# A change to a kernel

A Trainium2 kernel in Tile for eight cores. Each change is traced through the code before it is run; then its result is given, and at the end why.

## The inputs

From the reference program:

~~~python
D_MODEL = 1024
BATCH = 1
SEQ = 2048
DEPTH = 1
CHUNK = 64
Q_BLOCK = 128
EPS = 1e-6
MLA_HEADS = 8
QK_NOPE_DIM = 64
QK_ROPE_DIM = 32
V_HEAD_DIM = 128
Q_LORA_RANK = 384
KV_LORA_RANK = 256
MLA_WIDTH = MLA_HEADS * V_HEAD_DIM
ROPE_THETA = 10000.0
GMLP_GROUPS = 8
GMLP_GROUP_DIM = 128
GMLP_WIDTH = GMLP_GROUPS * GMLP_GROUP_DIM
SPATIAL_BLOCK = 128
D_MIX = MLA_WIDTH + GMLP_WIDTH
IN_SPLITS = (
    Q_LORA_RANK,
    KV_LORA_RANK,
    QK_ROPE_DIM,
    MLA_WIDTH,
    GMLP_WIDTH,
    GMLP_WIDTH,
    GMLP_WIDTH,
)
D_IN = sum(IN_SPLITS)
kernel_name = "hybrid_gmlp_mla_parallel_heads"
_first_inputs = setup_float32
_narrow_inputs = setup_float32
~~~

The reference program's inputs, by name, type and shape, before any split over the cores:

~~~text
x: bfloat16 [1, 2048, 1024]
norm_in_g: bfloat16 [1024]
w_in: bfloat16 [1024, 4768]
q_norm_g: bfloat16 [384]
w_uq: bfloat16 [384, 768]
kv_norm_g: bfloat16 [256]
w_ukv: bfloat16 [256, 1536]
gmlp_ln_g: bfloat16 [1024]
gmlp_ln_b: bfloat16 [1024]
w_spatial: bfloat16 [8, 128, 128]
b_spatial: bfloat16 [8, 128]
out_norm_mla_g: bfloat16 [1024]
out_norm_gmlp_g: bfloat16 [1024]
w_out: bfloat16 [2048, 1024]
final_norm_g: bfloat16 [1024]
~~~

## The kernel

This version passes the check below.

~~~python
import math
import numpy as np
import concourse.bass as bass
from concourse import mybir
from concourse.masks import make_identity
from concourse.libnrt import (
    PhysicalAddress,
    get_dma_mask_from_physical,
    logical_to_physical_core_id,
)
F32 = mybir.dt.float32
F16 = mybir.dt.float16
BF16 = mybir.dt.bfloat16
ACTF = mybir.ActivationFunctionType
ALU = mybir.AluOpType
AX = mybir.AxisListType
D = 1024
SEQ = 2048
EPS = 1e-6
C_KR = 640
C_GM = 672
C_U = 1696
C_V = 2720
C_GG = 3744
F1 = 772
KA = 116
GROUPS = [list(range(8))]
POOL = mybir.EngineType.Pool
SP = mybir.EngineType.SP
def input_shard_spec():
    return {"x": (None, ("core_a", "core_b", "hbm"), None)}
def _angles():
    pos = np.arange(SEQ, dtype=np.float32)
    inv = (np.float32(10000.0) ** (-np.arange(0, 32, 2, dtype=np.float32) / np.float32(32))).astype(np.float32)
    ang = (pos[:, None] * inv[None, :]).astype(np.float32)
    return np.cos(ang), np.sin(ang)
def _rope_cols():
    c, s = _angles()
    t = np.ones((128, SEQ), np.float32)
    t[64:80], t[80:96] = c.T, c.T
    t[96:112], t[112:128] = -s.T, s.T
    return (t * np.float32(1.0 / math.sqrt(96.0))).astype(np.float32)
def _rope_rows():
    c, s = _angles()
    return np.concatenate([c, c, -s, s], axis=1).astype(np.float32)
def _mask_rows():
    t = np.zeros((8, 32, 512), np.float16)
    for i in range(16):
        r, o = i // 2, (i % 2) * 128
        t[r, 4 + i, o:o + 64] = -60000.0
        t[r, 4 + i, 256 + o + 64:256 + o + 128] = 60000.0
    t[:, 0:4, 256:512] = 1.0
    return t
def _peer(arm, to):
    first = arm.logical - arm.logical % 8
    phys = logical_to_physical_core_id(first + to, arm.node_id_4 & 1, trn_type="TRN2")
    pa = PhysicalAddress.from_phys(phys)
    mask = get_dma_mask_from_physical(arm.pa.phys, phys)
    return pa, mask
def kernel(tc, ins, outs):
    nc = tc.nc
    from contextlib import ExitStack
    rope_d = nc.inline_tensor(_rope_cols(), name="rope_c")
    rope2_d = nc.inline_tensor(_rope_rows(), name="rope_r")
    mask_d = nc.inline_tensor(_mask_rows(), name="mask_r")
    x_d = ins["x"].rearrange("o s d -> (o s) d")
    out_d = outs[0].rearrange("o s d -> (o s) d")
    win_d = ins["w_in"].rearrange("(c p) n -> p c n", p=128)
    wuq_d = ins["w_uq"].rearrange("(c p) n -> p c n", p=128)
    wukv_d = ins["w_ukv"].rearrange("(c p) n -> p c n", p=128)
    wout_d = ins["w_out"].rearrange("(c p) n -> p c n", p=128)
    def row(nm):
        return ins[nm].rearrange("(o n) -> o n", o=1)
    st = ExitStack()
    with st:
        sb = st.enter_context(tc.sbuf_pool(name="sb", bufs=1))
        ps = st.enter_context(tc.psum_pool(name="ps", bufs=1))
        BUFS = {"mm": 2, "s": 4, "o": 2}
        def psum(tag, shape, dt, name):
            return ps.tile(shape, dt, tag=tag, bufs=BUFS[tag], name=name)
        def rot(tag, bufs, shape, dt, name):
            return sb.tile(shape, dt, tag=tag, bufs=bufs, name=name)
        def behind(inst, prev):
            tc.add_manual_dep(inst.ins, prev.ins.name,
                              mybir.DependencyInfo(mybir.DependencyClass.NoSync, mybir.DependencyReason.SCHED_ONLY),
                              reason="issue order")
            return inst
        mhalf = sb.tile([128, 2], F32, name="mhalf")
        nc.gpsimd.memset(mhalf[:], -0.5)
        warm = sb.tile([128, 2], F32, name="warm")
        nc.gpsimd.memset(warm[:], 1.0)
        warm2 = sb.tile([128, 2], F32, name="warm2")
        nc.gpsimd.tensor_tensor(out=warm2[:], in0=warm[:], in1=mhalf[:], op=ALU.pow)
        warm3 = sb.tile([128, 2], F32, name="warm3")
        nc.scalar.activation(out=warm3[:], in_=warm[:], func=ACTF.Gelu)
        xt = sb.tile([128, 2, D], BF16, name="xt")
        nc.sync.dma_start(out=xt[:, 0, :], in_=x_d[0:128, :])
        grow = sb.tile([8, 128], BF16, name="grow")
        nc.scalar.dma_start(out=grow[:], in_=ins["norm_in_g"].rearrange("(c p) -> c p", p=128))
        gin = sb.tile([128, 8], F32, name="gin")
        nc.sync.dma_start(out=xt[:, 1, :], in_=x_d[128:256, :])
        idt = sb.tile([128, 128], F16, name="idt")
        make_identity(nc, idt[:])
        heat = sb.tile([128, 512], BF16, name="heat")
        nc.vector.memset(heat[:], 0.0)
        for i in range(10):
            hp_ = psum("mm", [128, 512], F32, "heat_ps")
            hm = nc.tensor.matmul(hp_[:], lhsT=heat[:, 0:128], rhs=heat[:], start=True, stop=True)
            if i > 5:
                behind(hm, gmm)
            if i == 5:
                gps = psum("o", [128, 8], F32, "gps")
                gmm = behind(nc.tensor.matmul(gps[:], lhsT=grow[:], rhs=idt[0:8, 0:8], start=True, stop=True), hm)
        w_lat = rot("w_lat", 1, [128, 8, C_GM], BF16, "w_lat")
        for c0, c1 in ((384, C_GM), (0, 384)):
            for j in range(2):
                nc.sync.dma_start(out=w_lat[:, 4 * j:4 * j + 4, c0:c1], in_=win_d[:, 4 * j:4 * j + 4, c0:c1])
        gL = sb.tile([128, 640], BF16, name="gL")
        nc.sync.dma_start(out=gL[:, 0:384], in_=row("q_norm_g").broadcast_to([128, 384]))
        nc.sync.dma_start(out=gL[:, 384:640], in_=row("kv_norm_g").broadcast_to([128, 256]))
        wukv = rot("p6", 3, [128, 2, 8, 192], BF16, "wukv")
        nc.sync.dma_start(out=wukv[:].rearrange("p c h d -> p c (h d)"), in_=wukv_d)
        wuq = rot("p6", 3, [128, 3, 768], BF16, "wuq")
        nc.sync.dma_start(out=wuq[:], in_=wuq_d)
        pid = nc.gpsimd.partition_id()
        rope = sb.tile([128, 256], F32, name="rope")
        rope2 = sb.tile([128, 2, 64], F32, name="rope2")
        nc.gpsimd.dma_start(out=rope2[:], in_=rope2_d[bass.ds(pid * 256, 256), :].rearrange("(b p) f -> p b f", p=128))
        rope_ld = nc.gpsimd.dma_start(out=rope[:], in_=rope_d[:, bass.ds(pid * 256, 256)])
        def load_cols(tag, name, c0, q=nc.sync, prev=None):
            t = rot(tag, 2, [128, 8, 1024], BF16, name)
            for j in range(2):
                d = q.dma_start(out=t[:, :, j * 512:(j + 1) * 512],
                                in_=win_d[:, :, c0 + j * 512:c0 + (j + 1) * 512])
                if prev is not None:
                    behind(d, prev)
            return t
        gr = sb.tile([32, 128], BF16, name="gr")
        nc.vector.memset(gr[:], 0.0)
        for i, nm in enumerate(("out_norm_mla_g", "out_norm_gmlp_g")):
            nc.sync.dma_start(out=gr[8 * i:8 * i + 8, :], in_=ins[nm].rearrange("(c p) -> c p", p=128))
        w_v = load_cols("wa", "w_v", C_V)
        w_u = rot("wa", 2, [128, 8, 1024], BF16, "w_u")
        nc.sync.dma_start(out=w_u[:, :, 0:512], in_=win_d[:, :, C_U:C_U + 512])
        snd1 = rot("snd1", 1, [128, 8, F1], F16, "snd1")
        rcv1 = sb.tile([128, 8, F1], F16, name="rcv1")
        oneh = sb.tile([128, 4], F32, name="oneh")
        ones1 = sb.tile([128, 1], BF16, name="ones1")
        latn = [sb.tile([128, 768], F16, name=f"latn{i}") for i in range(2)]
        negm = [sb.tile([128, 128], F16, name=f"negm{i}") for i in range(4)]
        for i in range(2):
            nc.vector.memset(latn[i][:, 640:768], 0.0)
        nc.vector.memset(snd1[:, :, 512 + 128:512 + 130], 1.0)
        nc.vector.memset(snd1[:, :, 512 + 258:512 + 260], 1.0)
        nc.vector.tensor_copy(out=oneh[:], in_=idt[:, 96:100])
        nc.vector.memset(ones1[:], 1.0)
        for i in range(4):
            nc.vector.memset(negm[i][:], 0.0)
        idb = sb.tile([128, 128], BF16, name="idb")
        nc.vector.tensor_copy(out=idb[:], in_=idt[:])
        def rsqrt(name, ms, n, prev=None, more=None, eng=nc.gpsimd):
            r_ = sb.tile([128, 2], F32, name=name)
            t_ = rot("rs_t", 4, [128, 2], F32, name + "_t")
            plus = eng.tensor_scalar(out=t_[:, 0:n], in0=ms, scalar1=EPS if more is None else more,
                                     scalar2=None if more is None else EPS, op0=ALU.add,
                                     **({} if more is None else {"op1": ALU.add}))
            inst = nc.gpsimd.tensor_tensor(out=r_[:, 0:n], in0=t_[:, 0:n], in1=mhalf[:, 0:n], op=ALU.pow)
            if prev is not None:
                behind(inst if eng is nc.vector else plus, prev)
            return r_, inst
        yT = sb.tile([128, 8, 256], F16, name="yT")
        sqd = sb.tile([128, 1024], BF16, name="sqd")
        x_pow = None
        for rb in range(2):
            ssx = sb.tile([128, 2], F32, name=f"ssx{rb}")
            nc.scalar.activation(out=sqd[:, 0:512], in_=xt[:, rb, 0:512], func=ACTF.Square, accum_out=ssx[:, 0:1],
                                 scale=1.0 / 32.0)
            nc.vector.scalar_tensor_tensor(out=sqd[:, 512:1024], in0=xt[:, rb, 512:1024], scalar=1.0 / 1024,
                                           in1=xt[:, rb, 512:1024], op0=ALU.mult, op1=ALU.mult, accum_out=ssx[:, 1:2])
            rx, x_pow = rsqrt(f"rx{rb}", ssx[:, 0:1], 1, x_pow, more=ssx[:, 1:2], eng=nc.vector)
            xn = rot("x2", 4, [128, D], F16, f"xn{rb}")
            xs = nc.vector.tensor_scalar(out=xn[:], in0=xt[:, rb, :], scalar1=rx[:, 0:1], scalar2=None, op0=ALU.mult)
            if rb == 0:
                behind(nc.vector.tensor_copy(out=gin[:], in_=gps[:]), xs)
            for c0, c1 in ((0, 5), (5, 8)):
                tp = psum("s", [128, c1 - c0, 128], F16, "xT_ps")
                for c in range(c0, c1):
                    nc.tensor.transpose(tp[:, c - c0, :], xn[:, c * 128:(c + 1) * 128], idt[:])
                dst = yT[:, c0:c1, rb * 128:(rb + 1) * 128]
                if c0 == 0:
                    nc.vector.tensor_tensor(out=dst, in0=tp[:], in1=gin[:, c0:c1].unsqueeze(2).broadcast_to([128, c1, 128]),
                                            op=ALU.mult)
                else:
                    for c in range(c0, c1):
                        nc.scalar.activation(out=dst[:, c - c0, :], in_=tp[:, c - c0, :], func=ACTF.Copy,
                                             scale=gin[:, c:c + 1])
        behind(rope_ld, x_pow)
        mrow = sb.tile([128, 512], F16, name="mrow")
        behind(nc.gpsimd.dma_start(out=mrow[96:128, :], in_=mask_d[bass.ds(pid, 1), :, :].rearrange("o p f -> (o p) f")),
               rope_ld)
        latT = sb.tile([128, 6, 256], F16, name="latT")
        wqa = rot("p6", 3, [128, 3, 8, 128], BF16, "wqa")
        wq4 = wuq[:].rearrange("p c (h d) -> p c h d", h=8)
        wkk = sb.tile([128, 2, 8, 64], BF16, name="wkk")
        lps = {}
        lat_mm = {}
        sslat = {}
        def lat_proj(part, rb, prev=None):
            c0, c1 = (384, 672) if part == "k" else (0, 384)
            lp = lps[part, rb] = psum("mm" if part == "k" else "s", [128, c1 - c0], F32, f"lps_{part}{rb}")
            for c in range(8):
                mm = nc.tensor.matmul(lp[:], lhsT=yT[:, c, rb * 128:(rb + 1) * 128], rhs=w_lat[:, c, c0:c1],
                                      start=(c == 0), stop=(c == 7))
                if prev is not None:
                    behind(mm, prev)
            lat_mm[part, rb] = mm
        def lat_stat(part, rb, prev=None):
            n = 256 if part == "k" else 384
            ss = sslat[part, rb] = sb.tile([128, 1], F32, name=f"ss_{part}{rb}")
            sq = nc.scalar.activation(out=sqd[:, 0:n], in_=lps[part, rb][:, 0:n], func=ACTF.Square, accum_out=ss[:],
                                      scale=1.0 / math.sqrt(n))
            if prev is not None:
                behind(sq, prev)
        def lat_k(rb):
            lps_k, ln_ = lps["k", rb], latn[rb]
            kr = rot("kr", 2, [128, 2, 32], F32, "kr")
            nc.vector.tensor_tensor(out=kr[:, 0, :], in0=lps_k[:, 256:288], in1=rope2[:, rb, 0:32], op=ALU.mult)
            nc.vector.tensor_tensor(out=kr[:, 1, 0:16], in0=lps_k[:, 272:288], in1=rope2[:, rb, 32:48], op=ALU.mult)
            nc.vector.tensor_tensor(out=kr[:, 1, 16:32], in0=lps_k[:, 256:272], in1=rope2[:, rb, 48:64], op=ALU.mult)
            nc.vector.tensor_tensor(out=ln_[:, 704:736], in0=kr[:, 0, :], in1=kr[:, 1, :], op=ALU.add)
            rl, pw = rsqrt(f"rk{rb}", sslat["k", rb][:], 1, x_pow)
            done = nc.vector.scalar_tensor_tensor(out=ln_[:, 384:640], in0=lps_k[:, 0:256], scalar=rl[:, 0:1],
                                                  in1=gL[:, 384:640], op0=ALU.mult, op1=ALU.mult)
            ktp = psum("o", [128, 3, 128], F16, "ktp")
            for c in range(3):
                tr = behind(nc.tensor.transpose(ktp[:, c, :], ln_[:, 384 + c * 128:512 + c * 128], idt[:]),
                            lat_mm["q", rb])
            cp = nc.scalar.copy(out=latT[:, 3:6, rb * 128:(rb + 1) * 128], in_=ktp[:])
            return pw, done, tr, cp
        lat_proj("k", 0)
        lat_proj("k", 1)
        lat_proj("q", 0)
        lat_stat("k", 0)
        lat_stat("k", 1)
        x_pow, lat_done, tr, cp = lat_k(0)
        lat_proj("q", 1, tr)
        lat_stat("q", 0, cp)
        x_pow, lat_done, tr, cp = lat_k(1)
        lat_stat("q", 1)
        behind(nc.vector.tensor_copy(out=wkk[:].rearrange("p c h d -> p (c h) d"),
                                     in_=wukv[:, :, :, 0:64].rearrange("p c h d -> p (c h) d")), lat_done)
        for rb in range(1):
            for j in range(2):
                vps = psum("mm", [128, 4, 128], F32, "vps")
                for c in range(2):
                    nc.tensor.matmul(vps[:], lhsT=latT[:, 3 + c, rb * 128:(rb + 1) * 128],
                                     rhs=wukv[:, c, 4 * j:4 * j + 4, 64:192], start=(c == 0), stop=(c == 1))
                nc.scalar.copy(out=snd1[:, 4 * j:4 * j + 4, 512 + rb * 130:512 + rb * 130 + 128], in_=vps[:])
        for rb in range(2):
            tok = slice(rb * 128, (rb + 1) * 128)
            ln_ = latn[rb]
            rl, x_pow = rsqrt(f"rq{rb}", sslat["q", rb][:], 1, x_pow)
            lat_done = nc.vector.scalar_tensor_tensor(out=ln_[:, 0:384], in0=lps["q", rb][:], scalar=rl[:, 0:1],
                                                      in1=gL[:, 0:384], op0=ALU.mult, op1=ALU.mult)
            qtp = psum("s", [128, 3, 128], F16, "qtp")
            for c in range(3):
                nc.tensor.transpose(qtp[:, c, :], ln_[:, c * 128:(c + 1) * 128], idt[:])
            nc.vector.tensor_copy(out=latT[:, 0:3, tok], in_=qtp[:])
            if rb == 0:
                behind(nc.vector.tensor_copy(out=wqa[:, :, :, 0:96], in_=wq4[:]), lat_done)
        for rb in range(1, 2):
            for j in range(2):
                vps = psum("mm", [128, 4, 128], F32, "vps")
                for c in range(2):
                    nc.tensor.matmul(vps[:], lhsT=latT[:, 3 + c, rb * 128:(rb + 1) * 128],
                                     rhs=wukv[:, c, 4 * j:4 * j + 4, 64:192], start=(c == 0), stop=(c == 1))
                nc.scalar.copy(out=snd1[:, 4 * j:4 * j + 4, 512 + rb * 130:512 + rb * 130 + 128], in_=vps[:])
        behind(nc.gpsimd.tensor_copy(out=wqa[:, :, :, 96:112], in_=wq4[:, :, :, 80:96]), x_pow)
        behind(nc.gpsimd.tensor_copy(out=wqa[:, :, :, 112:128], in_=wq4[:, :, :, 64:80]), x_pow)
        kro = behind(nc.gpsimd.tensor_copy(out=snd1[64:96, :, 256:512],
                                           in_=latT[64:96, 5, :].unsqueeze(1).broadcast_to([32, 8, 256])), x_pow)
        mro = behind(nc.gpsimd.tensor_copy(out=snd1[96:128, :, 256:512],
                                           in_=mrow[96:128, 256:512].unsqueeze(1).broadcast_to([32, 8, 256])), kro)
        for hp in range(4):
            kps = psum("o", [128, 256], F32, "kps")
            for c in range(2):
                nc.tensor.matmul(kps[:], lhsT=wkk[:, c, 2 * hp:2 * hp + 2, :].rearrange("p h d -> p (h d)"),
                                 rhs=latT[:, 3 + c, :], start=(c == 0), stop=(c == 1))
            nc.scalar.copy(out=snd1[0:64, 2 * hp, 256:512], in_=kps[0:64, :])
            nc.scalar.copy(out=snd1[0:64, 2 * hp + 1, 256:512], in_=kps[64:128, :])
        for hp in range(4):
            qps = psum("s", [128, 2, 256], F32, "qps")
            for j in range(2):
                for c in range(3):
                    q_mm = nc.tensor.matmul(qps[:, j, :], lhsT=wqa[:, c, 2 * hp + j, :], rhs=latT[:, c, :],
                                            start=(c == 0), stop=(c == 2))
            hs = slice(2 * hp, 2 * hp + 2)
            nc.vector.tensor_tensor(out=snd1[:, hs, 0:256], in0=qps[:],
                                    in1=rope[:].unsqueeze(1).broadcast_to([128, 2, 256]), op=ALU.mult)
            nc.vector.tensor_tensor(out=snd1[64:96, hs, 0:256], in0=snd1[64:96, hs, 0:256],
                                    in1=snd1[96:128, hs, 0:256], op=ALU.add)
            (nc.vector if hp == 3 else nc.gpsimd).tensor_copy(
                out=snd1[96:128, hs, 0:256], in_=mrow[96:128, 0:256].unsqueeze(1).broadcast_to([32, 2, 256]))
        with tc.collective(replica_groups=GROUPS, shared_outs=[rcv1[:]], sems=1) as cc:
            (recv,) = cc.sems
            inc = cc.remote_dma_broadcast_einops(rcv1[:], snd1[:], remote_sem=recv, rearrange="R p S f -> S p R f")
            cc.wait_inc(recv, inc, acquire=[rcv1[:]])
            sent = cc.last_trigger
        behind(nc.gpsimd.dma_start(out=w_u[:, :, 512:1024], in_=win_d[:, :, C_U + 512:C_U + 1024]), sent)
        w_gg = load_cols("wb", "w_gg", C_GG, nc.gpsimd, sent)
        lng = sb.tile([128, 1024], BF16, name="lng")
        behind(nc.gpsimd.dma_start(out=lng[:], in_=row("gmlp_ln_g").broadcast_to([128, 1024])), sent)
        lnb = sb.tile([128, 1024], BF16, name="lnb")
        behind(nc.gpsimd.dma_start(out=lnb[:], in_=row("gmlp_ln_b").broadcast_to([128, 1024])), sent)
        w_gm = load_cols("wb", "w_gm", C_GM, nc.gpsimd, sent)
        wsp = sb.tile([128, 8, 128], BF16, name="wsp")
        behind(nc.gpsimd.dma_start(out=wsp[:], in_=ins["w_spatial"].rearrange("g t s -> t g s")), sent)
        bsp = sb.tile([128, 1024], BF16, name="bsp")
        behind(nc.gpsimd.dma_start(out=bsp[:], in_=ins["b_spatial"].rearrange("(o g) n -> o (g n)", o=1).broadcast_to([128, 1024])), sent)
        fin = rot("gB", 1, [128, 1024], BF16, "fin")
        behind(nc.gpsimd.dma_start(out=fin[:], in_=row("final_norm_g").broadcast_to([128, 1024])), sent)
        gT_ps = psum("o", [128, 32], BF16, "gT_ps")
        nc.tensor.transpose(gT_ps[:], gr[:], idb[0:32, 0:32])
        gT = sb.tile([128, 32], F32, name="gT")
        nc.vector.tensor_copy(out=gT[:], in_=gT_ps[:])
        OM_G, OG_G = 0, 8
        def gcol(base, c):
            return gT[:, base + c:base + c + 1]
        vh = sb.tile([128, 2, 1024], F16, name="vh")
        for rb in range(2):
            vg = rot("vg", 2, [128, 1024], F16, "vg")
            bst = rot("bst", 2, [128, 2, 6], F32, "bst")
            for j in range(2):
                vp = psum("mm", [128, 512], F32, "vp")
                for c in range(8):
                    mm = nc.tensor.matmul(vp[:], lhsT=yT[:, c, rb * 128:(rb + 1) * 128],
                                          rhs=w_v[:, c, j * 512:(j + 1) * 512], start=(c == 0), stop=(c == 7))
                    if rb == 0 and j == 0:
                        behind(mm, q_mm)
                nc.scalar.activation(out=vg[:, j * 512:(j + 1) * 512], in_=vp[:], func=ACTF.Gelu)
                nc.vector.bn_stats(out=bst[:, j, :], in_=vg[:, j * 512:(j + 1) * 512])
            mv = rot("mv", 2, [128, 2], F32, "mv")
            nc.vector.bn_aggr(out=mv[:], in_=bst[:])
            rv, _ = rsqrt(f"rv{rb}", mv[:, 1:2], 1)
            nc.vector.tensor_scalar(out=vh[:, rb, :], in0=vg[:], scalar1=mv[:, 0:1], scalar2=rv[:, 0:1],
                                    op0=ALU.subtract, op1=ALU.mult)
        uT = sb.tile([128, 8, 256], BF16, name="uT")
        sgm = sb.tile([128, 8, 256], BF16, name="sgm")
        sgg = sb.tile([128, 8, 256], BF16, name="sgg")
        def gate_unit(w_, dst, fn, base, fp):
            up = psum("mm", [128, 2, 256], F32, "up")
            for j in range(2):
                f = fp * 2 + j
                for c in range(8):
                    nc.tensor.matmul(up[:, j, :], lhsT=w_[:, c, f * 128:(f + 1) * 128], rhs=yT[:, c, :],
                                     start=(c == 0), stop=(c == 7))
            if fn is None:
                th = sb.tile([128, 2, 256], F32, name="th")
                nc.scalar.activation(out=th[:], in_=up[:], func=ACTF.Tanh, scale=0.5)
                nc.vector.scalar_tensor_tensor(out=dst[:, 2 * fp:2 * fp + 2, :], in0=th[:], scalar=1.0, in1=up[:],
                                               op0=ALU.add, op1=ALU.mult)
                for j in range(2):
                    f = fp * 2 + j
                    nc.vector.tensor_scalar(out=dst[:, f, :], in0=dst[:, f, :], scalar1=gcol(base, f), scalar2=0.5,
                                            op0=ALU.mult, op1=ALU.mult)
                return None
            act = nc.scalar.activation(out=dst[:, 2 * fp:2 * fp + 2, :], in_=up[:], func=fn)
            if base is not None:
                for j in range(2):
                    f = fp * 2 + j
                    if base == OG_G:
                        nc.gpsimd.tensor_tensor(out=dst[:, f, :], in0=dst[:, f, :],
                                                in1=gcol(base, f).broadcast_to([128, 256]), op=ALU.mult)
                    else:
                        act = nc.scalar.activation(out=dst[:, f, :], in_=dst[:, f, :], func=ACTF.Copy, scale=gcol(base, f))
            return act
        def qsl(p1, qb):
            return rcv1[0:p1, qb // 2, (qb % 2) * 128:(qb % 2) * 128 + 128]
        def ksl(p1, kb):
            return rcv1[0:p1, kb // 2, 256 + (kb % 2) * 128:256 + (kb % 2) * 128 + 128]
        def vsl(kb):
            return rcv1[:, kb // 2, 512 + (kb % 2) * 130:512 + (kb % 2) * 130 + 129]
        nrm = [0]
        def row_max(qb):
            slot = nrm[0] % 4
            ng = negm[nrm[0] // 4]
            nrm[0] += 1
            nk = qb + 1
            nch = (nk + 3) // 4
            mst = rot("mst", 4, [128, 4], F32, "mst")
            for ch in range(nch):
                k0, k1 = ch * 4, min(nk, ch * 4 + 4)
                sp = psum("s", [128, 4, 128], F32, "sp")
                kk = k0
                while kk < k1:
                    if kk + 2 <= k1:
                        n2 = (k1 - kk) // 2
                        rhs = rcv1[0:KA, kk // 2:kk // 2 + n2, 256:512].rearrange("p r (b k) -> p r b k", b=2)
                        nc.tensor.matmul(sp[:, kk - k0:kk - k0 + 2 * n2, :], lhsT=qsl(KA, qb), rhs=rhs,
                                         start=True, stop=True, skip_group_check=True)
                        kk += 2 * n2
                    else:
                        nc.tensor.matmul(sp[:, kk - k0, :], lhsT=qsl(KA, qb), rhs=ksl(KA, kk),
                                         start=True, stop=True, skip_group_check=True)
                        kk += 1
                if nch == 1:
                    nc.vector.tensor_reduce(out=ng[:, 96 + slot:97 + slot], in_=sp[:, 0:k1 - k0, :], axis=AX.XY,
                                            op=ALU.max, negate=True)
                else:
                    nc.vector.tensor_reduce(out=mst[:, ch:ch + 1], in_=sp[:, 0:k1 - k0, :], axis=AX.XY, op=ALU.max)
            if nch > 1:
                nc.vector.tensor_reduce(out=ng[:, 96 + slot:97 + slot], in_=mst[:, 0:nch], axis=AX.X, op=ALU.max,
                                        negate=True)
        def spread_max(grp):
            mt = psum("o", [128, 128], F16, "mt")
            nc.tensor.transpose(mt[:], negm[grp][:], idt[:])
            for i, qb in enumerate(order[4 * grp:4 * grp + 4]):
                nc.scalar.activation(out=rcv1[96:100, qb // 2, (qb % 2) * 128:(qb % 2) * 128 + 128], in_=mt[96:100, :],
                                     func=ACTF.Copy, scale=oneh[96:100, i:i + 1])
        def scores(qb):
            nk = qb + 1
            pT = rot("p6", 3, [128, 16, 128], F16, "pT")
            for ch in range((nk + 3) // 4):
                k0, k1 = ch * 4, min(nk, ch * 4 + 4)
                stp = psum("s", [128, 4, 128], F32, "stp")
                for kb in range(k0, k1):
                    nc.tensor.matmul(stp[:, kb - k0, :], lhsT=ksl(KA, kb), rhs=qsl(KA, qb), start=True, stop=True)
                nc.scalar.activation(out=pT[:, k0:k1, :], in_=stp[:, 0:k1 - k0, :], func=ACTF.Exp)
            return pT
        def values(qb, pT, dst):
            nk = qb + 1
            op_ = psum("o", [128, 129], F32, "o_ps")
            for kb in range(nk):
                nc.tensor.matmul(op_[:], lhsT=pT[:, kb, :], rhs=vsl(kb), start=(kb == 0), stop=(kb == nk - 1))
            rc = rot("rc", 4, [128, 1], F32, "rc")
            nc.vector.reciprocal(out=rc[:], in_=op_[:, 128:129])
            nc.vector.tensor_scalar(out=dst, in0=op_[:, 0:128], scalar1=rc[:], scalar2=None, op0=ALU.mult)
        wsT = sb.tile([128, 8, 128], BF16, name="wsT")
        def spatial():
            wsp_ps = psum("o", [128, 8, 128], BF16, "wsp_ps")
            for g in range(8):
                nc.tensor.transpose(wsp_ps[:, g, :], wsp[:, g, :], idb[:])
            nc.vector.tensor_copy(out=wsT[:], in_=wsp_ps[:])
            nc.vector.memset(wsT[64:128, :, 0:64], 0.0)
            for op, gl in ((ALU.mult, lng), (ALU.add, lnb)):
                for rb in range(2):
                    nc.gpsimd.tensor_tensor(out=vh[:, rb, :], in0=vh[:, rb, :], in1=gl[:], op=op)
        HALF = [[15, 13, 11, 9, 7, 5, 3, 1], [14, 12, 10, 8, 6, 4, 2, 0]]
        ROWS = [1, 0]
        order = HALF[0] + HALF[1]
        units = [(w_u, uT, ACTF.Gelu, None, fp) for fp in range(4)]
        units += [(w_gg, sgg, ACTF.Silu, OG_G, fp) for fp in range(4)]
        units += [(w_gm, sgm, ACTF.Silu if fp < 3 else None, OM_G, fp) for fp in range(4)]
        todo = list(order)
        def one_max():
            row_max(todo.pop(0))
            if nrm[0] in (4, 8, 16):
                spread_max(nrm[0] // 4 - 1)
        for i, u in enumerate(units):
            if i == 11:
                warm4 = sb.tile([128, 2], F32, name="warm4")
                behind(nc.scalar.activation(out=warm4[:], in_=warm[:], func=ACTF.Exp), act)
            act = gate_unit(*u)
            if i == 9:
                spatial()
            for _ in range(0 if i < 1 else 2 if i == 4 else 1):
                one_max()
        w_og = rot("wa", 2, [128, 8, 1024], BF16, "w_og")
        w_om = rot("wa", 2, [128, 8, 1024], BF16, "w_om")
        for j in range(2):
            nc.sync.dma_start(out=w_og[:, j * 4:(j + 1) * 4, :], in_=wout_d[:, 8 + j * 4:8 + (j + 1) * 4, :])
        for j in range(2):
            nc.sync.dma_start(out=w_om[:, j * 4:(j + 1) * 4, :], in_=wout_d[:, j * 4:(j + 1) * 4, :])
        t1 = sb.tile([128, 8, 256], BF16, name="t1")
        sq1 = sb.tile([128, 8, 256], BF16, name="sq1")
        bT = sb.tile([128, 8, 256], BF16, name="bT")
        acc = rot("w_lat", 1, [128, 2, 1024], F32, "acc")
        def mix(g):
            mp = psum("mm", [128, 2, 128], F32, "mp")
            for rb in range(2):
                nc.tensor.matmul(mp[:, rb, :], lhsT=vh[:, rb, g * 128:(g + 1) * 128], rhs=wsT[:, g, :],
                                 start=True, stop=True)
            m1 = rot("m1", 2, [128, 256], BF16, "m1")
            nc.vector.tensor_tensor(out=m1[:].rearrange("p (r t) -> p r t", r=2), in0=mp[:],
                                    in1=bsp[:, g * 128:(g + 1) * 128].unsqueeze(1).broadcast_to([128, 2, 128]),
                                    op=ALU.add)
            nc.vector.tensor_tensor(out=t1[:, g, :], in0=m1[:], in1=uT[:, g, :], op=ALU.mult)
            nc.gpsimd.tensor_tensor(out=sq1[:, g, :], in0=t1[:, g, :], in1=t1[:, g, :], op=ALU.mult)
            nc.vector.tensor_tensor(out=bT[:, g, :], in0=t1[:, g, :], in1=sgg[:, g, :], op=ALU.mult)
        rgs = []
        def gmlp_norm():
            ssg = psum("mm", [128, 2], F32, "ssg")
            for rb in range(2):
                for g in range(8):
                    nc.tensor.matmul(ssg[:, rb:rb + 1], lhsT=sq1[:, g, rb * 128:(rb + 1) * 128], rhs=ones1[:],
                                     start=(g == 0), stop=(g == 7))
            msg = sb.tile([128, 2], F32, name="msg")
            nc.vector.tensor_scalar(out=msg[:], in0=ssg[:], scalar1=1.0 / 1024, scalar2=None, op0=ALU.mult)
            rgs.append(rsqrt("rg", msg[:], 2)[0])
        def gmlp_mm(rb, j):
            op_ = psum("mm", [128, 512], F32, "gout")
            for g in range(8):
                nc.tensor.matmul(op_[:], lhsT=bT[:, g, rb * 128:(rb + 1) * 128],
                                 rhs=w_og[:, g, j * 512:(j + 1) * 512], start=(g == 0), stop=(g == 7))
            return op_
        def gmlp_acc(op_, rb, j):
            return nc.vector.scalar_tensor_tensor(out=acc[:, rb, j * 512:(j + 1) * 512], in0=op_[:],
                                                  scalar=rgs[0][:, rb:rb + 1], in1=xt[:, rb, j * 512:(j + 1) * 512],
                                                  op0=ALU.mult, op1=ALU.add)
        def gmlp_out(rb, j):
            gmlp_acc(gmlp_mm(rb, j), rb, j)
        snd2 = [[sb.tile([128, 128], F16, name=f"snd2_{h}_{i}") for i in range(8)] for h in range(2)]
        rcv2 = [sb.tile([128, 8, 128], F16, name=f"rcv2_{i}") for i in range(2)]
        hout = [rot("x2", 4, [128, 1024], BF16, f"hout{i}") for i in range(2)]
        gath = [rot("wb", 2, [128, 8, 1024], BF16, f"gath{i}") for i in range(2)]
        ov = out_d.rearrange("(r b p) d -> b p r d", b=2, p=128)
        def send_half(cc, h):
            for arm in tc.SwitchCoreId([POOL]):
                me = arm.logical % 8
                for i, qb in enumerate(HALF[h]):
                    pa, mask = _peer(arm, qb // 2)
                    cc.remote_dma(rcv2[h][:, me, :], snd2[h][i][:], remote_sem=cc.sems[h], pid=pa.pnc,
                                  routing_id=pa.rid, dma_engine_mask=mask)
            cc.wait_inc(cc.sems[h], 4 * 16 + 4 * 8, acquire=[rcv2[h][:]])
        def finish_a(h):
            rb = ROWS[h]
            o_ = rcv2[h]
            ss = sb.tile([128, 1], F32, name=f"sso{rb}")
            nc.scalar.activation(out=sqd[:], in_=o_[:].rearrange("p r d -> p (r d)"), func=ACTF.Square,
                                 accum_out=ss[:], scale=1.0 / 32.0)
            rm, _ = rsqrt(f"rm{rb}", ss[:], 1)
            aT = rot("x2", 4, [128, 8, 128], BF16, f"aT{rb}")
            for q in range(2):
                tp = psum("o", [128, 4, 128], F16, "oT_ps")
                for k in range(4):
                    nc.tensor.transpose(tp[:, k, :], o_[:, 4 * q + k, :], idt[:])
                gate = nc.vector.tensor_tensor(out=aT[:, 4 * q:4 * q + 4, :], in0=tp[:],
                                               in1=sgm[:, 4 * q:4 * q + 4, rb * 128:(rb + 1) * 128], op=ALU.mult)
            return rm, aT, gate
        def finish_b(h, rm, aT):
            rb = ROWS[h]
            hh = rot("snd1", 1, [128, 2, 1024], F32, f"hh{rb}")
            sh = sb.tile([128, 3], F32, name=f"ssh{rb}")
            for j, sl in enumerate((slice(0, 512), slice(512, 896), slice(896, 1024))):
                op_ = psum("mm", [128, sl.stop - sl.start], F32, "mout")
                for k in range(8):
                    nc.tensor.matmul(op_[:], lhsT=aT[:, k, :], rhs=w_om[:, k, sl], start=(k == 0), stop=(k == 7))
                nc.vector.scalar_tensor_tensor(out=hh[:, 0, sl], in0=op_[:], scalar=rm[:, 0:1], in1=acc[:, rb, sl],
                                               op0=ALU.mult, op1=ALU.add)
                if j < 2:
                    nc.scalar.activation(out=sqd[:, sl], in_=hh[:, 0, sl], func=ACTF.Square, accum_out=sh[:, j:j + 1],
                                         scale=1.0 / 32.0)
                if j == 0:
                    nc.vector.tensor_tensor(out=hh[:, 1, sl], in0=hh[:, 0, sl], in1=fin[:, sl], op=ALU.mult)
                    cut = sl.stop
            nc.vector.scalar_tensor_tensor(out=sqd[:, sl], in0=hh[:, 0, sl], scalar=1.0 / 1024, in1=hh[:, 0, sl],
                                           op0=ALU.mult, op1=ALU.mult, accum_out=sh[:, 2:3])
            s1 = sb.tile([128, 1], F32, name=f"s1{rb}")
            nc.vector.tensor_scalar(out=s1[:], in0=sh[:, 0:1], scalar1=sh[:, 1:2], scalar2=EPS, op0=ALU.add, op1=ALU.add)
            s2 = sb.tile([128, 1], F32, name=f"s2{rb}")
            total = nc.vector.tensor_tensor(out=s2[:], in0=s1[:], in1=sh[:, 2:3], op=ALU.add)
            rh = sb.tile([128, 1], F32, name=f"rh{rb}")
            nc.gpsimd.tensor_tensor(out=rh[:], in0=s2[:], in1=mhalf[:, 0:1], op=ALU.pow)
            behind(nc.vector.tensor_tensor(out=hh[:, 1, cut:1024], in0=hh[:, 0, cut:1024], in1=fin[:, cut:1024],
                                           op=ALU.mult), total)
            nc.vector.tensor_scalar(out=hout[rb][:, 0:640], in0=hh[:, 1, 0:640], scalar1=rh[:, 0:1], scalar2=None,
                                    op0=ALU.mult)
            nc.scalar.activation(out=hout[rb][:, 640:1024], in_=hh[:, 1, 640:1024], func=ACTF.Copy, scale=rh[:, 0:1])
        def gather(cc, h):
            rb = ROWS[h]
            g = gath[h]
            if h == 0:
                groups = [(q, 0, 1024, cc.sems[2 + i]) for i, q in enumerate(((1,), (4, 5), (2, 3), (6, 7)))]
            else:
                groups = [((q,), 0, 1024, cc.sems[6 + i]) for i, q in enumerate((1, 4, 5, 2, 6, 3, 7))]
            for arm in tc.SwitchCoreId([POOL, SP]):
                me = arm.logical % 8
                if me == 0:
                    nc.sync.dma_start(out=ov[rb][:, 0, :], in_=hout[rb][:])
                    for ranks, lo, hi, sem in groups:
                        cc.wait_inc(sem, sum(16 if k < 4 else 8 for k in ranks), acquire=[g[:, ranks[0]:ranks[-1] + 1, lo:hi]])
                        nc.sync.dma_start(out=ov[rb][:, ranks[0]:ranks[-1] + 1, lo:hi],
                                          in_=g[:, ranks[0]:ranks[-1] + 1, lo:hi])
                else:
                    pa, mask = _peer(arm, 0)
                    for ranks, lo, hi, sem in groups:
                        if me in ranks:
                            cc.remote_dma(g[:, me, lo:hi], hout[rb][:, lo:hi], remote_sem=sem, pid=pa.pnc,
                                          routing_id=pa.rid, dma_engine_mask=mask)
        with tc.collective(replica_groups=GROUPS, shared_outs=[rcv2[0][:], rcv2[1][:], gath[0][:], gath[1][:]],
                           sems=13) as cc:
            gout = [lambda rb=rb, j=j: gmlp_out(rb, j) for rb in (1, 0) for j in range(2)]
            p = scores(order[0])
            for g in range(4):
                mix(g)
            fill = [lambda g=g: mix(g) for g in range(4, 8)] + [one_max, gmlp_norm, one_max, one_max, one_max] + gout[:2]
            for i in range(8):
                pn = scores(order[i + 1])
                for _ in range(2):
                    if fill and i < 7:
                        fill.pop(0)()
                if i == 3:
                    spread_max(2)
                values(order[i], p, snd2[0][i][:])
                p = pn
            send_half(cc, 0)
            for i in range(8, 16):
                pn = scores(order[i + 1]) if i < 15 else None
                values(order[i], p, snd2[1][i - 8][:])
                p = pn
                if i == 9:
                    rm, aT, _ = finish_a(0)
                if i == 10:
                    finish_b(0, rm, aT)
            send_half(cc, 1)
            gather(cc, 0)
            gout[2]()
            last = gmlp_mm(0, 1)
            rm, aT, gate = finish_a(1)
            behind(gmlp_acc(last, 0, 1), gate)
            finish_b(1, rm, aT)
            gather(cc, 1)
~~~

## The check

Each version is built for the chip and then run in the instruction-level simulator with its race detector on. The run must end, and the outputs must be finite and agree with the reference within bounds. A version can fail by a data race, a semaphore race, a deadlock, NaN or inf, wrong values, a read of memory that it has not written, or a refusal by the build. The simulator fills memory that was never written with NaN and refuses most reads of bytes that still belong to an earlier tile. Tile gives a tile its slot at its first write; tiles of one tag take their slots in the order in which the code first writes them, while other ready work may be reordered; a deadlock over slots is found when the kernel is built.

## Change 1, to the kernel above

~~~diff
--- before.py
+++ after.py
@@ -27,6 +27,7 @@
 GROUPS = [list(range(8))]
 POOL = mybir.EngineType.Pool
 SP = mybir.EngineType.SP
+DVE = mybir.EngineType.DVE
 def input_shard_spec():
     return {"x": (None, ("core_a", "core_b", "hbm"), None)}
 def _angles():
@@ -101,7 +102,7 @@
         nc.sync.dma_start(out=xt[:, 1, :], in_=x_d[128:256, :])
         idt = sb.tile([128, 128], F16, name="idt")
         make_identity(nc, idt[:])
-        heat = sb.tile([128, 512], BF16, name="heat")
+        heat = rot("heat", 1, [128, 512], BF16, "heat")
         nc.vector.memset(heat[:], 0.0)
         for i in range(10):
             hp_ = psum("mm", [128, 512], F32, "heat_ps")
@@ -355,7 +356,7 @@
                     nc.tensor.matmul(up[:, j, :], lhsT=w_[:, c, f * 128:(f + 1) * 128], rhs=yT[:, c, :],
                                      start=(c == 0), stop=(c == 7))
             if fn is None:
-                th = sb.tile([128, 2, 256], F32, name="th")
+                th = rot("vg", 2, [128, 2, 256], F32, "th")
                 nc.scalar.activation(out=th[:], in_=up[:], func=ACTF.Tanh, scale=0.5)
                 nc.vector.scalar_tensor_tensor(out=dst[:, 2 * fp:2 * fp + 2, :], in0=th[:], scalar=1.0, in1=up[:],
                                                op0=ALU.add, op1=ALU.mult)
@@ -511,8 +512,9 @@
             gmlp_acc(gmlp_mm(rb, j), rb, j)
         snd2 = [[sb.tile([128, 128], F16, name=f"snd2_{h}_{i}") for i in range(8)] for h in range(2)]
         rcv2 = [sb.tile([128, 8, 128], F16, name=f"rcv2_{i}") for i in range(2)]
-        hout = [rot("x2", 4, [128, 1024], BF16, f"hout{i}") for i in range(2)]
-        gath = [rot("wb", 2, [128, 8, 1024], BF16, f"gath{i}") for i in range(2)]
+        hout = [rot("vg", 2, [128, 1026], BF16, "hout0"), rot("x2", 4, [128, 1024], BF16, "hout1")]
+        early = rot("heat", 1, [128, 512], BF16, "early")
+        gath = [rot("wb", 2, [128, 8, 1026 if i else 1024], BF16, f"gath{i}") for i in range(2)]
         ov = out_d.rearrange("(r b p) d -> b p r d", b=2, p=128)
         def send_half(cc, h):
             for arm in tc.SwitchCoreId([POOL]):
@@ -566,17 +568,60 @@
             nc.vector.tensor_scalar(out=hout[rb][:, 0:640], in0=hh[:, 1, 0:640], scalar1=rh[:, 0:1], scalar2=None,
                                     op0=ALU.mult)
             nc.scalar.activation(out=hout[rb][:, 640:1024], in_=hh[:, 1, 640:1024], func=ACTF.Copy, scale=rh[:, 0:1])
+        def finish_last(cc, h, rm, aT):
+            rb = ROWS[h]
+            hh = rot("snd1", 1, [128, 2, 1024], F32, f"hh{rb}")
+            sh = sb.tile([128, 3], F32, name=f"ssh{rb}")
+            for j, sl in enumerate((slice(0, 512), slice(512, 896), slice(896, 1024))):
+                op_ = psum("mm", [128, sl.stop - sl.start], F32, "mout")
+                for k in range(8):
+                    nc.tensor.matmul(op_[:], lhsT=aT[:, k, :], rhs=w_om[:, k, sl], start=(k == 0), stop=(k == 7))
+                nc.vector.scalar_tensor_tensor(out=hh[:, 0, sl], in0=op_[:], scalar=rm[:, 0:1], in1=acc[:, rb, sl],
+                                               op0=ALU.mult, op1=ALU.add)
+                if j < 2:
+                    nc.scalar.activation(out=sqd[:, sl], in_=hh[:, 0, sl], func=ACTF.Square, accum_out=sh[:, j:j + 1],
+                                         scale=1.0 / 32.0)
+                if j == 0:
+                    nc.vector.tensor_tensor(out=early[:], in0=hh[:, 0, sl], in1=fin[:, sl], op=ALU.mult)
+                    cut = sl.stop
+            for arm in tc.SwitchCoreId([POOL]):
+                me = arm.logical % 8
+                if me:
+                    pa, mask = _peer(arm, 0)
+                    cc.remote_dma(gath[1][:, me, 0:512], early[:], remote_sem=cc.sems[13], pid=pa.pnc,
+                                  routing_id=pa.rid, dma_engine_mask=mask)
+            nc.vector.scalar_tensor_tensor(out=sqd[:, sl], in0=hh[:, 0, sl], scalar=1.0 / 1024, in1=hh[:, 0, sl],
+                                           op0=ALU.mult, op1=ALU.mult, accum_out=sh[:, 2:3])
+            s1 = sb.tile([128, 1], F32, name=f"s1{rb}")
+            nc.vector.tensor_scalar(out=s1[:], in0=sh[:, 0:1], scalar1=sh[:, 1:2], scalar2=EPS, op0=ALU.add, op1=ALU.add)
+            s2 = sb.tile([128, 1], F32, name=f"s2{rb}")
+            total = nc.vector.tensor_tensor(out=s2[:], in0=s1[:], in1=sh[:, 2:3], op=ALU.add)
+            rh = hout[rb][:, 1024:1026].bitcast(F32)
+            nc.gpsimd.tensor_tensor(out=rh, in0=s2[:], in1=mhalf[:, 0:1], op=ALU.pow)
+            behind(nc.vector.tensor_tensor(out=hh[:, 1, cut:1024], in0=hh[:, 0, cut:1024], in1=fin[:, cut:1024],
+                                           op=ALU.mult), total)
+            nc.vector.tensor_scalar(out=hout[rb][:, 512:768], in0=hh[:, 1, 512:768], scalar1=rh, scalar2=None, op0=ALU.mult)
+            nc.scalar.activation(out=hout[rb][:, 768:1024], in_=hh[:, 1, 768:1024], func=ACTF.Copy, scale=rh)
+            nc.vector.tensor_scalar(out=hout[rb][:, 0:512], in0=early[:], scalar1=rh, scalar2=None, op0=ALU.mult)
         def gather(cc, h):
             rb = ROWS[h]
             g = gath[h]
             if h == 0:
                 groups = [(q, 0, 1024, cc.sems[2 + i]) for i, q in enumerate(((1,), (4, 5), (2, 3), (6, 7)))]
             else:
-                groups = [((q,), 0, 1024, cc.sems[6 + i]) for i, q in enumerate((1, 4, 5, 2, 6, 3, 7))]
-            for arm in tc.SwitchCoreId([POOL, SP]):
+                groups = [((q,), 512, 1026, cc.sems[6 + i]) for i, q in enumerate((1, 4, 5, 2, 6, 3, 7))]
+            for arm in tc.SwitchCoreId([POOL, SP, DVE] if h else [POOL, SP]):
                 me = arm.logical % 8
                 if me == 0:
-                    nc.sync.dma_start(out=ov[rb][:, 0, :], in_=hout[rb][:])
+                    nc.sync.dma_start(out=ov[rb][:, 0, :], in_=hout[rb][:, 0:1024])
+                    if h:
+                        cc.wait_inc(cc.sems[13], 3 * 16 + 4 * 8, acquire=[g[:, 1:8, 0:512]])
+                        for (k,), lo, hi, sem in groups:
+                            cc.wait_inc(sem, 16 if k < 4 else 8, acquire=[g[:, k, 512:1026]])
+                            nc.vector.tensor_scalar(out=g[:, k, 0:512], in0=g[:, k, 0:512],
+                                                    scalar1=g[:, k, 1024:1026].bitcast(F32), scalar2=None, op0=ALU.mult)
+                            nc.sync.dma_start(out=ov[rb][:, k, :], in_=g[:, k, 0:1024])
+                        continue
                     for ranks, lo, hi, sem in groups:
                         cc.wait_inc(sem, sum(16 if k < 4 else 8 for k in ranks), acquire=[g[:, ranks[0]:ranks[-1] + 1, lo:hi]])
                         nc.sync.dma_start(out=ov[rb][:, ranks[0]:ranks[-1] + 1, lo:hi],
@@ -588,7 +633,7 @@
                             cc.remote_dma(g[:, me, lo:hi], hout[rb][:, lo:hi], remote_sem=sem, pid=pa.pnc,
                                           routing_id=pa.rid, dma_engine_mask=mask)
         with tc.collective(replica_groups=GROUPS, shared_outs=[rcv2[0][:], rcv2[1][:], gath[0][:], gath[1][:]],
-                           sems=13) as cc:
+                           sems=14) as cc:
             gout = [lambda rb=rb, j=j: gmlp_out(rb, j) for rb in (1, 0) for j in range(2)]
             p = scores(order[0])
             for g in range(4):
@@ -618,5 +663,5 @@
             last = gmlp_mm(0, 1)
             rm, aT, gate = finish_a(1)
             behind(gmlp_acc(last, 0, 1), gate)
-            finish_b(1, rm, aT)
+            finish_last(cc, 1, rm, aT)
             gather(cc, 1)
~~~

### Trace

1. The hunks, in order.
 - `DVE = mybir.EngineType.DVE` is a new name.
 - `heat` moves to `rot("heat", 1, ...)`, 1024 bytes per partition.
 - `th` leaves its own slot for tag `vg` (2 slots).
 - `hout[0]` becomes [128, 1026] BF16 under `vg`; `hout[1]` stays under `x2`; `early` is a second tile of tag `heat`; `gath[1]` grows to 1026 columns under `wb`.
 - `finish_last` replaces `finish_b` for h = 1. It sends `early` on `cc.sems[13]` and puts the row factor `rh` in columns 1024:1026 of `hout[0]`.
 - `gather` for h = 1 sends 512:1026 and, on core 0, scales columns 0:512 on the Vector engine in a switch that names DVE.
 - `sems` goes from 13 to 14.

2. Tag `heat`. `heat` is written by `nc.vector.memset(heat[:], 0.0)` and read by ten matmuls in the opening loop. `early` is first written in `finish_last` at j == 0. Both are 512 BF16, 1024 bytes, with one slot. Is `heat` read after `early` takes the slot? No later line names `heat`, so its release needs only those ten matmuls. `rot` is defined above the `heat` line. Closed.

3. Tag `vg`, 2 slots, sized to 2052 bytes plus padding. First writes run vg(rb 0), vg(rb 1), `th`, `hout[0]`. `th` is made once: only fp == 3 of `w_gm` has `fn is None`, which is unit 11. It takes the slot of vg(rb 0), whose last readers are `bn_stats` and the `vh[:, 0, :]` tensor_scalar, both before the units. `hout[0]` takes the slot of vg(rb 1), last read for `vh[:, 1, :]`. Does any reader of those depend on `hout[0]`? None does, so no slot cycle forms.

4. Tag `x2`, 4 slots: xn0, xn1, aT1, hout1, then aT0. ROWS is [1, 0], so h = 0 makes aT1 and hout1, and h = 1 makes aT0. aT0 reuses xn0's slot, freed after the opening transposes. The fifth tile `hout[0]` no longer lands here. Closed.

5. Space. `wb` is sized to 8·1026·2 = 16416 bytes against 16384, so plus 32 for each of two slots. `vg` grows by 4 bytes plus padding per slot. The separate `th` slot of 2048 bytes disappears, as do the `rh0` tile and nothing else of size. The sum falls.

6. `finish_last`, reads against writes. `hh[:, 0, sl]` is written for 0:512, 512:896 and 896:1024. `early` gets `hh[:, 0, 0:512] * fin[:, 0:512]`, and `cut` = 512. Then `hh[:, 1, 512:1024]` is written and read as 512:768 and 768:1024. Is the unwritten `hh[:, 1, 0:512]` read anywhere? The last line takes `in0=early[:]`, so it is not. `sh` columns 0 and 1 come from the Square accumulators and column 2 from the last `scalar_tensor_tensor`; after the loop `sl` is still slice(896, 1024), as in `finish_b`. The three sums cover 1024 columns.

7. `rh = hout[rb][:, 1024:1026].bitcast(F32)`: rb = 0, a tile of 1026 columns, byte offset 2048, two BF16 that make one F32 per partition. The offset is a multiple of 4, which meets the alignment rule on the Trainium skill's SBUF page. Pool writes it from SBUF inputs `s2` and `mhalf`; Vector and Scalar read it as a [128, 1] fp32 operand. On core 0 the received copy is at byte k·2052 + 2048: k = 1 gives 4100, k = 7 gives 16412, both multiples of 4. Legal.

8. Is all that is sent written? Senders send `hout[0][:, 512:1026]`: 512:768 by Vector, 768:1024 by Scalar, 1024:1026 by Pool. All three writers stand before `gather(cc, 1)` in the trace, and Tile tracks them. Core 0 stores `hout[rb][:, 0:1024]`, whose 0:512 comes from the last `tensor_scalar`. For h = 0, `hout[1]` has exactly 1024 columns, and the slice 0:1024 is whole.

9. Semaphore 13. Increments come from me = 1..7 once each: 16 for 1, 2, 3 and 8 for 4..7, by the weights `16 if k < 4 else 8`. The sum is 48 + 32 = 80. The wait is `3 * 16 + 4 * 8` = 80. Only the full total meets it, and it is awaited once, so no partial set of senders can satisfy it. Indices used are 0, 1, 2..5, 6..12, 13: fourteen. Each of 6..12 has one sender and one wait of 16 or 8.

10. Core 0, first, middle and last trips of `for (k,), lo, hi, sem in groups`. k = 1: waits 16, acquires `g[:, 1, 512:1026]`, Vector scales `g[:, 1, 0:512]` by `g[:, 1, 1024:1026]`, SP stores `g[:, 1, 0:1024]`. k = 2 (fourth) and k = 7 (last, wait 8) repeat it. Columns 0:512 were acquired for ranks 1..7 by the sem 13 wait, ahead of the loop. Could a peer's later write meet the in-place scaling? The second message of rank k covers 512:1026 only, and each rank has its own row, so the bytes are disjoint. The scaling reads and writes exactly the same range, not a partial overlap. Vector write to SP read is a tracked dependency, and DVE is listed in the switch.

11. Can a peer's early message reach core 0 while `gath[1]`'s slot still holds `w_gm`? The `wb` order is w_gg, w_gm, gath0, gath1, and gath[1] is still in `shared_outs`. The early send is inside the same `with tc.collective`, after `send_half` and `gather(cc, 0)`. `w_gm` is last read in unit 11, before the collective's traced instructions. How the ready signal is built is not printed; the early message uses the same `cc.remote_dma` on the same shared output as the old sends did. No new access to the old tile appears.

12. A cycle across cores? The Pool order is gather 0, early switch, pow, gather 1. Core 0's waits in gather 0 need peers' `hout[1]` sends, which need only `send_half(cc, 0)` data. Peers never wait on core 0's gather 1. The early switch's arm 0 is empty because of `if me:`; nothing there waits. How the builder treats an arm without instructions is not printed.

13. Values. Peers' and core 0's columns 0:512 are now rounded to BF16 before the factor `rh` and again after it, where they were rounded once. That adds about 2^-9 relative error. The product order `hh * fin * rh` is unchanged. This is small against a BF16 output.

14. Weighing. No certain fault was met. The riskiest new access is the Vector scaling of `g[:, k, 0:512]` on core 0, whose bytes are closed by `cc.wait_inc(cc.sems[13], 3 * 16 + 4 * 8, acquire=[g[:, 1:8, 0:512]])` and whose factor is closed by `acquire=[g[:, k, 512:1026]]`. What remains is builder behaviour for a DVE switch and an empty arm. The forecast is a pass.

Verdict before the run: it passes the check (chance of passing: 79 in 100).

### Result

The version produced NaN or inf.

~~~text
concourse.bass_interp.WorkerFailure: Worker process crashed during simulation: 2 (exit code 1), 4 (exit code 1), 7 (exit code 1)
Worker 2 raised bass_rust.NonfiniteError: hout0_932 has 1 nan elements, 0.0015199416342412452%
(The other workers' errors are in this exception's `raised`, and on stderr.)
~~~

## Trying a fix

Workers 2, 4 and 7 crashed, and worker 2 reports one NaN element in `hout0_932`. The share, 0.00151994 %, is one in 65792 = 128 · 514, the size of `hout[0][:, 512:1026]`, the slice which `gather(cc, 1)` sends. The change writes an fp32 `rh` over columns 1024:1026 through `rh = hout[rb][:, 1024:1026].bitcast(F32)`, but the `cc.remote_dma` reads those columns as BF16. Column 1024 is then the low mantissa half of `rh`. Its 16 bits are arbitrary, and 254 of 65536 patterns are BF16 NaNs, about one in two cores over 128 partitions. The factor itself is finite. A repair can put only finite BF16 values in the message and keep the factor's precision. A rounded high part and its remainder do so with the existing send; core 0 adds them back into an fp32 tile, so its own bitcast goes too.

~~~diff
--- before.py
+++ after.py
@@ -515,4 +515,6 @@
         hout = [rot("vg", 2, [128, 1026], BF16, "hout0"), rot("x2", 4, [128, 1024], BF16, "hout1")]
         early = rot("heat", 1, [128, 512], BF16, "early")
+        fac = sb.tile([128, 8], F32, name="fac")
+        nc.vector.memset(fac[:], 0.0)
         gath = [rot("wb", 2, [128, 8, 1026 if i else 1024], BF16, f"gath{i}") for i in range(2)]
         ov = out_d.rearrange("(r b p) d -> b p r d", b=2, p=128)
@@ -597,6 +599,9 @@
             s2 = sb.tile([128, 1], F32, name=f"s2{rb}")
             total = nc.vector.tensor_tensor(out=s2[:], in0=s1[:], in1=sh[:, 2:3], op=ALU.add)
-            rh = hout[rb][:, 1024:1026].bitcast(F32)
+            rh_t = sb.tile([128, 1], F32, name=f"rh{rb}")
+            rh = rh_t[:, 0:1]
             nc.gpsimd.tensor_tensor(out=rh, in0=s2[:], in1=mhalf[:, 0:1], op=ALU.pow)
+            nc.vector.tensor_copy(out=hout[rb][:, 1024:1025], in_=rh)
+            nc.vector.tensor_tensor(out=hout[rb][:, 1025:1026], in0=rh, in1=hout[rb][:, 1024:1025], op=ALU.subtract)
             behind(nc.vector.tensor_tensor(out=hh[:, 1, cut:1024], in0=hh[:, 0, cut:1024], in1=fin[:, cut:1024],
                                            op=ALU.mult), total)
@@ -619,6 +624,8 @@
                         for (k,), lo, hi, sem in groups:
                             cc.wait_inc(sem, 16 if k < 4 else 8, acquire=[g[:, k, 512:1026]])
+                            nc.vector.tensor_tensor(out=fac[:, k:k + 1], in0=g[:, k, 1024:1025],
+                                                    in1=g[:, k, 1025:1026], op=ALU.add)
                             nc.vector.tensor_scalar(out=g[:, k, 0:512], in0=g[:, k, 0:512],
-                                                    scalar1=g[:, k, 1024:1026].bitcast(F32), scalar2=None, op0=ALU.mult)
+                                                    scalar1=fac[:, k:k + 1], scalar2=None, op0=ALU.mult)
                             nc.sync.dma_start(out=ov[rb][:, k, :], in_=g[:, k, 0:1024])
                         continue
~~~

Both extra columns now hold finite BF16 numbers, and their sum gives `rh` to about 2^-17, far inside the rounding of the output. Message width, semaphores and counts stay. `fac` and `rh0` add at most a padded slot each, less than the 2048 bytes that `th` gave up. `fac` is first written outside the switch, so no slot is taken in an arm. What core 0 does after the receive was not confirmed by the failed run and is the main risk left. Chance of passing: 82 in 100.

The patched version passed the check.

The run confirms that finite BF16 parts in the last two columns clear the NaN and that core 0's adding and scaling pass; the patched version was not run on a chip. This cures the fault and keeps the early send and the message width. It gives up the bit-exact fp32 factor for peers' columns 0:512 and adds Vector work before the send. "about one in two cores" is wrong: 0.5 is the expected NaN count per core, and about 39 % of cores would hold one.

## Why change 1 failed

The rule that decides the case is that the simulator tests a send's source in the dtype which the send declares, and not only the outputs. It is read from the message, and the run agrees with it. Before the change `rh` stayed in an F32 tile of its own, and `hout` held only BF16 results, so no send covered fp32 bits.

On a chip only the checker objects: source and destination dtypes agree, so the transfer is a plain copy without a cast.

The trace in hindsight. Steps 7 and 8 are true as far as they go, but they stop short. Step 7 checked the alignment of `rh` and its fp32 readers, and ended with "Legal." Step 8 then listed who writes 512:1026 and asked only whether the bytes were written. Neither asked under which dtype the send reads them. Step 14 then went wrong: it named the Vector scaling on core 0 as the riskiest new access and left only builder behaviour open, while the fault lay in the send.

The printed code showed it: `hout[0]` is declared BF16, `groups` has `512, 1026`, and the send carries no bitcast, while core 0 reads the factor through `scalar1=g[:, k, 1024:1026].bitcast(F32)`. The check lists NaN or inf as a failure, so a misread bit pattern was a possible one; that a send's source is tested too, and not only the outputs, shows only in the message. The patched version ran with the DVE switch and the empty arm in place, so what step 14 left open did not fail.

Step 4 miscounts: `hout[0]` was the sixth tile of `x2`, since `aT0` is the fifth; nothing turns on it. The counts in steps 5, 9 and 10 recount correctly.

To carry over. When a change packs fp32 bits into spare columns of a BF16 tile, check every access that covers those columns, DMAs included, for the dtype it declares: the low half of an fp32 can read as a BF16 NaN.
